# A change to a kernel

A Trainium2 kernel in raw Bass. Each change is traced through the code before it is run; then its result is given, and at the end why.

## The inputs

From the reference program:

~~~python
D_MODEL = 1024
BATCH = 1
SEQ = 512
DEPTH = 2
DEC_BATCH = 8
DEC_SEQ = 8
PAST_LEN = 4096
PAGE_SIZE = 128
HEAD_DIM = 64
HG_HEADS = 4
HG_DK = 64
HG_DV = 64
ATT_HEADS = 6
GLA_HEADS = 6
GLA_DK = 32
GLA_DV = 64
GLA_GATE_RANK = 16
GLA_TAU = 16.0
MIX_WIDTH = HG_HEADS * HG_DV + ATT_HEADS * HEAD_DIM + GLA_HEADS * GLA_DV
D_FF = 4 * D_MODEL
D_PLE = 256
ROPE_THETA = 500000.0
ROT_FRACTION = 4
DILATED_PATTERNS = ((128, 1), (512, 4), (2048, 16))
MAX_WINDOW = 2048
QUERY_BLOCK = 128
RECUR_CHUNK = 64
EPS = 1e-6
IN_SPLITS = (HG_HEADS * HG_DK, HG_HEADS * HG_DK, HG_HEADS * HG_DV, HG_HEADS * HG_DV,
             ATT_HEADS * HEAD_DIM, ATT_HEADS * HEAD_DIM, ATT_HEADS * HEAD_DIM,
             GLA_HEADS * GLA_DK, GLA_HEADS * GLA_DK, GLA_HEADS * GLA_DV, GLA_GATE_RANK, GLA_HEADS * GLA_DV)
D_IN = sum(IN_SPLITS)
kernel_name = 'hybrid_hgrn2_dilated_gla_decode_step'
_drawn_inputs = setup_inputs
def setup_inputs(seed: int = 0) -> dict:
    key = jax.random.key(seed)
    ks = jax.random.split(key, 24)
    f32 = jnp.float32
    win = min(MAX_WINDOW, PAST_LEN)
    def nrm(k, shape, scale):
        return jax.random.normal(k, shape, f32) * scale
    def gain(k, n):
        return 1.0 + 0.1 * jax.random.normal(k, (DEPTH, n), f32)
    return {
        'x_prompt': nrm(ks[0], (BATCH, SEQ, D_MODEL), 1.0),
        'x_sample': nrm(ks[1], (DEC_BATCH, DEC_SEQ, D_MODEL), 1.0),
        'state_hgrn': nrm(ks[2], (DEPTH, DEC_BATCH, HG_HEADS, HG_DK, HG_DV), 0.5),
        'state_gla': nrm(ks[3], (DEPTH, DEC_BATCH, GLA_HEADS, GLA_DK, GLA_DV), 0.5),
        'cache_k': nrm(ks[4], (DEPTH, DEC_BATCH, win, ATT_HEADS, HEAD_DIM), 1.0),
        'cache_v': nrm(ks[5], (DEPTH, DEC_BATCH, win, ATT_HEADS, HEAD_DIM), 1.0),
        'p_prompt': nrm(ks[6], (DEPTH, BATCH, SEQ, D_PLE), 1.0),
        'p_sample': nrm(ks[7], (DEPTH, DEC_BATCH, DEC_SEQ, D_PLE), 1.0),
        'norm_pre_mix': gain(ks[8], D_MODEL),
        'w_in': nrm(ks[9], (DEPTH, D_MODEL, D_IN), D_MODEL ** -0.5),
        'hgrn_lb': nrm(ks[10], (DEPTH, HG_HEADS * HG_DK), 0.5),
        'hgrn_norm': gain(ks[11], HG_HEADS * HG_DV),
        'attn_norm': gain(ks[12], ATT_HEADS * HEAD_DIM),
        'gla_w_gate2': nrm(ks[13], (DEPTH, GLA_GATE_RANK, GLA_HEADS * GLA_DK), GLA_GATE_RANK ** -0.5),
        'gla_b_gate': nrm(ks[14], (DEPTH, GLA_HEADS * GLA_DK), 0.1),
        'gla_norm': gain(ks[15], GLA_HEADS * GLA_DV),
        'w_out': nrm(ks[16], (DEPTH, MIX_WIDTH, D_MODEL), MIX_WIDTH ** -0.5),
        'norm_post_mix': gain(ks[17], D_MODEL),
        'norm_pre_mlp': gain(ks[18], D_MODEL),
        'w_up': nrm(ks[19], (DEPTH, D_MODEL, D_FF), D_MODEL ** -0.5),
        'w_down': nrm(ks[20], (DEPTH, D_FF, D_MODEL), D_FF ** -0.5),
        'norm_post_mlp': gain(ks[21], D_MODEL),
        'w_ple_gate': nrm(ks[22], (DEPTH, D_MODEL, D_MODEL), D_MODEL ** -0.5),
        'w_ple': nrm(ks[23], (DEPTH, D_PLE, D_MODEL), D_PLE ** -0.5),
    }
def setup_inputs(seed=0):
    import zlib
    import numpy as np
    out = dict(_drawn_inputs(seed))
    spreads = {}
    factors = {}
    for name, (base, spread) in spreads.items():
        noise = np.random.default_rng([zlib.crc32(name.encode()), seed]).standard_normal(out[name].shape)
        drawn = base * np.exp(spread * noise) if base else spread * noise
        out[name] = __import__('jax').numpy.asarray(drawn.astype(out[name].dtype))
    for name, factor in factors.items():
        out[name] = (out[name] * factor).astype(out[name].dtype)
    return out
~~~

## The kernel

This version passes the check below. Parts that the changes do not touch are left out, as marked.

~~~python
import math
from contextlib import ExitStack
import numpy as np
import concourse.bass as bass
from concourse import mybir
from concourse.alu_op_type import AluOpType as ALU
F32 = mybir.dt.float32
F32R = mybir.dt.float32r
U32 = mybir.dt.uint32
ACT = mybir.ActivationFunctionType
AX_X = mybir.AxisListType.X
P = 128
D_MODEL, DEPTH = 1024, 2
SEQ, DEC_BATCH, DEC_SEQ = 512, 8, 8
NEW = DEC_BATCH * DEC_SEQ
T = SEQ + NEW
HALF = T // 2
KT = D_MODEL // P
# ... lines 19 to 23 left out
TT = SEQ // P
# ... lines 25 to 32 left out
ROUNDS, ACROSS = 3, 4
# ... lines 34 to 43 left out
IN1 = ["hf0", "hf1", "gq1", "hq0", "hq1", "gq0", "gk0", "gk1"]
# ... lines 45 to 53 left out
RAW = 4
SPLITS = 3
FIRST = 2
SPLIT = list(range(FIRST, R_PLE)) + list(range(R_UP, UNITS))
HEADS = 10
HEAD_AT = [(0, 0, 64), (0, 64, 64), (1, 0, 64), (1, 64, 64)] + \
# ... lines 60 to 64 left out
SMALL = [l for l, h in enumerate(LEVELS) if 2 * h <= DEC_SEQ]
LIN = (["sum_pre", "hf0", "hf1", "gq1", "hq0", "z0", "z1", "hq1", "gq0", "gk0", "gk1"]
# ... lines 67 to 70 left out
Q = {name: i for i, name in enumerate(LIN)}
assert len(Q) == len(LIN)
SIDE = [f"ple{n}" for n in range(KT)] + [f"down{c}{n}" for c in range(CHUNKS) for n in range(KT)]
D = {name: i for i, name in enumerate(SIDE)}
NORMS = ["sum_pre", "sum_att", "sum_mix", "sum_mlp", "sum_down"]
# ... lines 76 to 81 stand in the diff
def slot_of(r):
    return r % RAW
def former(r):
    return max((q for q in range(r) if slot_of(q) == slot_of(r)), default=None)
# ... lines 86 to 88 left out
C_COS = 4 * P
C_SIN = C_COS + T
# ... lines 91 to 94 left out
C_NBIAS = C_SBIAS + KEYS
C_SCALE = C_NBIAS + ROUNDS * NEW
C_EPS = C_SCALE + 1
C_END = C_EPS + 1
C_RESET = C_END
W_PRE, W_MIX, W_MLP, W_DOWN, W_O = 0, 8, 16, 24, 32
# ... lines 101 to 103 left out
W_G2 = 47
W_END = W_G2 + 2 * P
# ... lines 106 to 113 left out
    read = np.concatenate([j[wide], j[j >= WIN - 512]])
# ... lines 115 to 158 left out
        self.eng, self.sem, self.up, self.n = eng, sem, up, at(sem, 0)[1]
# ... lines 160 to 167 left out
def build(nc, x_t, consts, params, w_first, p_t, s0_in, w_units, ck, cv,
          y_out, kp_out, kn_out, vp_out, vn_out, ck_out, cv_out, sp_out, ss_out):
    with ExitStack() as ctx:
        def sb(name, cols):
            return ctx.enter_context(nc.sbuf_tensor(name, [P, cols], F32))
# ... lines 173 to 179 left out
        h_sb = sb("h", KT * T)
# ... lines 181 to 184 left out
        raw_sb = sb("raw", RAW * 1024)
        con = sb("con", C_END)
        par = sb("par", W_END)
# ... lines 188 to 190 left out
        H = h_sb[:, :].rearrange("p (k t) -> p k t", k=KT)
# ... lines 192 to 194 left out
        IDENT, ONES = con[:, C_IDENT:C_IDENT + P], con[:, C_ONES:C_ONES + P]
        HEADSUM, ROT = con[:, C_HEADSUM:C_HEADSUM + P], con[:, C_ROT:C_ROT + P]
        COS, SIN = con[:, C_COS:C_COS + T], con[:, C_SIN:C_SIN + T]
        EPS_C = con[:, C_EPS:C_EPS + 1]
        NMAX, SUM, REC = small[:, 0:4], small[:, 4:8], small[:, 8:12]
        NMAXS, SUMS, RECS = small[:, 12:15], small[:, 15:16], small[:, 16:18]
        LB, OMLB, LBT = small[:, 20:22], small[:, 22:24], small[:, 24:32]
        RSTOK, RSP = small[:, 32:32 + TT + 1], rsp_sb[:, :]
# ... lines 203 to 209 stand in the diff
        xn_hi, xn_split = ctx.enter_context(nc.semaphore("xn_hi")), ctx.enter_context(nc.semaphore("xn_split"))
        w0_hi, w0_split = ctx.enter_context(nc.semaphore("w0_hi")), ctx.enter_context(nc.semaphore("w0_split"))
        s_table = ctx.enter_context(nc.semaphore("s_table"))
        s_par0 = ctx.enter_context(nc.semaphore("s_par0"))
        s_w0 = [ctx.enter_context(nc.semaphore(f"s_w0_{i}")) for i in range(RAW)]
# ... lines 215 to 223 left out
        lin_mm, lin_ev = sem("lin_mm"), sem("lin_ev")
# ... lines 225 to 255 left out
        total_of, before = {}, {}
        def up(s, n):
            total_of[s.num] = total_of.get(s.num, 0) + n
            return s, n
        def at(s, n):
            return s, before.get(s.num, 0) + n
        def used_up(r):
# ... lines 263 to 266 left out
            if r < R_OUT:
                return lin_mm, Q[IN2[r - R_IN2]] + 1
            if r < R_PLE:
                return lin_mm, Q[f"out{r - R_OUT}"] + 1
            if r < R_UP:
                return side_mm, D[f"ple{4 * (r - R_PLE) + 3}"] + 1
            if r < R_GATE:
                c, j = divmod(r - R_UP, 2 * KT)
                return (lin_mm, Q[f"up{c * KT + j}"] + 1) if j < KT else (side_mm, D[f"down{c}{j - KT}"] + 1)
            return lin_mm, Q[f"gate{r - R_GATE}"] + 1
        def freed(r):
# ... lines 278 to 284 stand in the diff
            if 2 * h <= DEC_SEQ:
                v = tile.rearrange("p r (n w) -> p (r n) w", w=2 * h)
                n = 4 * T // (2 * h)
# ... lines 288 to 295 left out
            if sample:
                return tile[:, :, SEQ:T].rearrange("p r (n w) -> p r n w", w=DEC_SEQ)
            return tile[:, :, 0:SEQ].rearrange("p r (n w) -> p r n w", w=CH)
        def v_cols(h):
            return 64 * h
        block = ctx.enter_context(nc.Block())
        @block.sync
        def _(sp):
            def pair_of_tiles(i):
                sp.dma_start(h_sb[:, 2 * i * T:2 * (i + 1) * T], x_t[:, 2 * i * T:2 * (i + 1) * T]).then_inc(*up(s_x[i], 16))
            def first_unit(i):
                sp.dma_start(raw_sb[:, i * 1024:(i + 1) * 1024], w_first[0, i * P:(i + 1) * P, :]).then_inc(*up(s_w0[i], 16))
# ... lines 308 to 318 stand in the diff
            sp.dma_start(con[:, C_COS:C_SCALE], consts[:, C_COS:C_SCALE]).then_inc(*up(s_rest, 16))
        mixer = ctx
        arena_at = here()
        arena = mixer.enter_context(nc.sbuf_tensor("arena", [P, 16640], F32))
        tail_at = here()
        tail = mixer.enter_context(nc.sbuf_tensor("tail", [P, 12544], F32))
        more_at = here()
        more_sb = mixer.enter_context(nc.sbuf_tensor("more", [P, 4096], F32))
        def part_at(name, where, cols):
            return nc.alloc_sbuf_tensor_at(name, [P, cols], F32R, offset=where)
        xnh_sb, xnl_sb = part_at("xn_hi_part", x_at, KT * T), part_at("xn_lo_part", h_at, KT * T)
        NH, NL = (v[:, :].rearrange("p (k t) -> p k t", k=KT) for v in (xnh_sb, xnl_sb))
        win_sb = [part_at(f"win_part{i}", at_, 2048) for i, at_ in
                  enumerate((more_at, more_at + 8192, tail_at + 4 * 3200, arena_at + 4 * 12032, arena_at + 4 * 14080))]
        SQ_FIRST = arena[:, 4608:4608 + KT * T].rearrange("p (k t) -> p k t", k=KT)
        def next_hi(act, k):
            nc.scalar.activation(NH[:, k], H[:, k], ACT.Copy, scale=par[:, W_PRE + k:W_PRE + k + 1]).then_inc(*up(xn_hi, 1))
        def next_lo(dve, k, at_layer):
            dve.wait_ge(xn_hi, KT * at_layer + k + 1)
            nc.vector.scalar_tensor_tensor(NL[:, k], H[:, k], par[:, W_PRE + k:W_PRE + k + 1], NH[:, k].bitcast(F32),
                                           ALU.mult, ALU.subtract).then_inc(*up(xn_split, 1))
        def first_hi(act, i, at_layer):
            act.wait_ge(s_w0[i], 16 * (at_layer + 1))
            nc.scalar.activation(win_sb[3 + i][:, 0:1024], raw_sb[:, i * 1024:(i + 1) * 1024], ACT.Copy).then_inc(*up(w0_hi, 1))
        def first_lo(dve, i, at_layer):
            dve.wait_ge(w0_hi, FIRST * at_layer + i + 1)
            nc.vector.tensor_tensor(win_sb[3 + i][:, 1024:2048], raw_sb[:, i * 1024:(i + 1) * 1024],
                                    win_sb[3 + i][:, 0:1024].bitcast(F32), ALU.subtract).then_inc(*up(w0_split, 1))
        def add_square(dve, k, at_layer, squares):
            dve.wait_ge(sq_pre, KT * at_layer + k + 1)
# ... lines 349 to 383 stand in the diff
                names = "abcde"[:len(dram.shape) - 1]
                return dram[layer:layer + 1].rearrange(f"l {' '.join(names)} -> (l {names[0]}) {' '.join(names[1:])}")
            def copy_cache(pool, b):
# ... lines 387 to 390 left out
            def parts(name, where, cols):
                return nc.alloc_sbuf_tensor_at(f"{name}{layer}", [P, cols], F32R, offset=where)
# ... lines 393 to 402 left out
            I_GATE = I_UP + 2 * FT
# ... lines 404 to 409 left out
            Q4, K4 = area(0, 4 * T, 4), area(4 * T, 4 * T, 4)
# ... lines 411 to 434 left out
            def w_hi_part(i):
                return win_sb[w_slot(i)][:, 0:1024]
            def w_lo_part(i):
                return win_sb[w_slot(i)][:, 1024:2048]
# ... lines 439 to 474 left out
            def _(sp):
# ... lines 476 to 544 left out
            def _(pool):
# ... lines 546 to 556 left out
                def pre_scale(i):
                    pool.wait_ge(*at(lin_ev, Q[IN2[i]] + 1))
                    nc.gpsimd.tensor_tensor(proj[IN2[i]], proj[IN2[i]], RSP, ALU.mult).then_inc(*up(pre_scaled, 1))
                for h in range(HEADS):
# ... lines 561 to 563 left out
                    if h == 0:
                        pool.wait_ge(*at(qi_ready, 1))
                        pool.wait_ge(*at(lin_ev, Q["vs1"] + 1))
# ... lines 567 to 569 left out
                    nc.gpsimd.tensor_tensor(
                        vx, V[0:NEW, TT, v_cols(h):v_cols(h) + 64].rearrange("p (a v) -> p a v", a=1).to_broadcast([NEW, DEC_BATCH, 64]),
                        con[0:NEW, C_BATCH:C_BATCH + DEC_BATCH].rearrange("p (b a) -> p b a", a=1).to_broadcast([NEW, DEC_BATCH, 64]),
                        ALU.mult).then_inc(*up(vx_ready, 1))
# ... lines 574 to 579 left out
                nc.gpsimd.tensor_tensor(GATES[:, 0:2], GATES[:, 0:2], PT_IN, ALU.mult).then_inc(*up(gate_ready, 1))
                pool.wait_ge(*at(gate_sig, 2))
                nc.gpsimd.tensor_tensor(GATES[:, 2:5], GATES[:, 2:5], LV[0][:, 0:3], ALU.mult).then_inc(*up(gate_ready, 1))
# ... lines 583 to 594 left out
            def _(pe):
                def claim(name):
                    q = Q[name]
                    if layer > 0 or q >= 2:
                        pe.wait_ge(*at(lin_ev, q - 1))
                    return pair[q % 2]
                def sum_pre():
                    ps = home("sum_pre")
                    if layer == 0:
                        pe.wait_ge(s_con, 32)
                    pe.wait_ge(acc_pre, (KT - 1) * (layer + 1))
                    for tt in range(TT + 1):
                        t = slice(tt * P, (tt + 1) * P) if tt < TT else slice(T - P, T)
                        nc.tensor.matmul(ps[:, 1, HALF + tt:HALF + tt + 1], RSP[:, t], ONES[:, 0:1], start=True, stop=True)
                    for half in range(2):
                        mm = nc.tensor.matmul(ps[:, half, 0:HALF], ONES, RSP[:, half * HALF:(half + 1) * HALF],
                                              start=True, stop=True)
                    mm.then_inc(*up(lin_mm, 1))
                def steps(ps, wh, wl, k):
                    cols = slice(k * P, (k + 1) * P)
                    for half in range(2):
                        out, t = ps[:, half, 0:HALF], slice(half * HALF, (half + 1) * HALF)
                        nc.tensor.matmul(out, wh[:, cols], XH[:, k, t], start=k == 0, stop=False)
# ... lines 618 to 657 stand in the diff
                        i = R_V + 4 * g + j
                        pe.wait_ge(*at(w_split, SPLIT.index(i) + 1))
                        for tt in (TT, 0, 1, 2, 3):
                            if g > 0 and j == 0 and tt < TT:
                                pe.wait_ge(*at(v_ev, tt + 1))
                            out = ps[:, 0, :] if tt == TT else bank[4 + tt]
                            t = slice(tt * P, (tt + 1) * P) if tt < TT else slice(T - P, T)
                            for k2 in range(2):
                                k, w = 2 * j + k2, slice(512 * k2, 512 * k2 + 512)
                                wh, wl = w_hi_part(i)[:, w], w_lo_part(i)[:, w]
# ... lines 668 to 670 left out
                            if tt == TT and j == 3:
                                mm.then_inc(*up(lin_mm, 1))
                        mm.then_inc(*up(v_used, 1))
                def project(n, lo=0, hi=6 * KT):
# ... lines 675 to 688 left out
                    if hi == 6 * KT:
                        mm.then_inc(*up(lin_mm, 1))
                def total(name, lhsT, tiles, ready):
                    ps = claim(name)
# ... lines 693 to 697 left out
                    mm.then_inc(*up(lin_mm, 1))
# ... lines 699 to 742 left out
                def sample_states(r):
# ... lines 744 to 747 left out
                    for h in range(HEADS):
                        if HEAD_AT[h][0] == r:
                            _, row, n = HEAD_AT[h]
# ... lines 751 to 1010 left out
            def _(act):
# ... lines 1012 to 1015 left out
                def evac(name, dst, func=ACT.Copy, **kw):
                    act.wait_ge(*at(lin_mm, Q[name] + 1))
                    A(two(dst), home(name)[:, :, 0:HALF], func, **kw).then_inc(*up(lin_ev, 1))
                def leading(dst, src, done):
                    return A(dst, src, ACT.Copy).then_inc(*up(done, 1))
                def split_w(i):
                    if i < RAW:
                        act.wait_ge(*at(s_w0[i], 0))
                    else:
                        act.wait_ge(*at(w_landed[slot_of(i)], 16 * loads(i)))
                    if w_former(i) is not None:
                        act.wait_ge(*at(*used_up(w_former(i))))
                    leading(w_hi_part(i), raw(i), w_hi)
                if layer > 0:
                    act.wait_ge(*at(lin_mm, 0))
                split_w(2)
# ... lines 1032 to 1037 stand in the diff
                A(RSTOK, home("sum_pre")[:, 1, HALF:HALF + TT + 1], ACT.Ln, scale=1.0 / D_MODEL, bias=EPS_C).then_inc(*up(rst_ln, 1))
                A(two(RSP), home("sum_pre")[:, :, 0:HALF], ACT.Ln, scale=1.0 / D_MODEL, bias=EPS_C).then_inc(*up(lin_ev, 1))
                act.wait_ge(*at(lin_ev, Q["sum_pre"] + 1))
                A(RSP, RSP, ACT.Exp, scale=-0.5).then_inc(*up(rs_ready, 1))
                act.wait_ge(*at(rst_ln, 1))
                A(RSTOK, RSTOK, ACT.Exp, scale=-0.5).then_inc(*up(rst_ln, 1))
# ... lines 1044 to 1046 left out
                act.wait_ge(*at(lin_ev, Q["hf1"] + 1))
# ... lines 1048 to 1050 left out
                act.wait_ge(*at(s_par0, 0))
                act.wait_ge(*at(lin_ev, Q["z0"]))
# ... lines 1053 to 1055 left out
                act.wait_ge(*at(lin_ev, Q["z1"] + 1))
# ... lines 1057 to 1072 left out
                for g in range(2):
                    act.wait_ge(*at(v_used, 4 * (g + 1)))
                    if g == 0:
                        act.wait_ge(*at(rst_ln, 2))
                        act.wait_ge(*at(lin_ev, Q["vs0"]))
                    A(V[0:NEW, TT, 512 * g:512 * g + 512], pair[Q[f"vs{g}"] % 2][P - NEW:P, 0, :], ACT.Copy,
                      scale=RSTOK[P - NEW:P, TT:TT + 1]).then_inc(*up(lin_ev, 1))
                    for tt in range(TT):
                        A(V[:, tt, 512 * g:512 * g + 512], bank[4 + tt], ACT.Copy, scale=RSTOK[:, tt:tt + 1]).then_inc(*up(v_ev, 1))
# ... lines 1082 to 1086 left out
                def rstd(name, dst, scale):
                    act.wait_ge(*at(lin_mm, Q[name] + 1))
                    A(two(dst), pair[Q[name] % 2][:, :, 0:HALF], ACT.Ln, scale=scale, bias=EPS_C).then_inc(*up(lin_ev, 1))
                    act.wait_ge(*at(lin_ev, Q[name] + 1))
                    A(dst, dst, ACT.Exp, scale=-0.5).then_inc(*up(rs_ready, 1))
                def kd_turned(tt):
                    m = P if tt < TT else NEW
                    act.wait_ge(*at(kdt_mm, tt + 1))
                    A(KDT[0:m, tt], bank[4 + tt % 2][0:m, :], ACT.Copy).then_inc(*up(kdt_ev, 1))
# ... lines 1096 to 1186 left out
                for u in range(len(COUPLES)):
# ... lines 1188 to 1200 left out
                    for i in range(2 * u, min(2 * u + 2, 5)):
                        A(SQO[i], SQO[i], ACT.Exp, scale=-0.5).then_inc(*up(rso_ready, 1))
# ... lines 1203 to 1217 left out
                A(SQA[:, :, SEQ:T], X[:, 2:5, SEQ:T], ACT.Square).then_inc(*up(sqa, 1))
# ... lines 1219 to 1223 left out
            def _(dve):
# ... lines 1225 to 1228 left out
                def split_w(i):
                    dve.wait_ge(*at(w_hi, SPLIT.index(i) + 1))
                    remainder(w_lo_part(i), raw(i), w_hi_part(i), w_split)
                def two(ap):
                    return ap.rearrange("p (a t) -> p a t", a=2)
                def evac(name, factor=None):
                    dve.wait_ge(*at(lin_mm, Q[name] + 1))
                    src, dst = home(name)[:, :, 0:HALF], two(proj[name])
                    ins = tt_(dst, src, two(RSP), ALU.mult) if factor is None else stt(dst, src, factor, two(RSP), ALU.mult, ALU.mult)
                    ins.then_inc(*up(lin_ev, 1))
                dve.wait_ge(*at(s_par0, 0))
                st.step(tt_(LBT[:, 0:2], par[:, W_LB:W_LB + 2], par[:, W_LB + 2:W_LB + 4], ALU.max))
                st.mark(tt_(LBT[:, 2:4], par[:, W_LB:W_LB + 2], LBT[:, 0:2], ALU.subtract))
# ... lines 1242 to 1247 stand in the diff
                st.step(nc.vector.reciprocal(LBT[:, 6:8], LBT[:, 6:8]))
                st.step(tt_(LBT[:, 6:8], LBT[:, 6:8], LBT[:, 4:6], ALU.mult))
                st.step(ts_(LB, LBT[:, 6:8], par[:, W_FLAG:W_FLAG + 1], None, ALU.mult))
                st.step(ts_(OMLB, LB, -1.0, 1.0, ALU.mult, ALU.add))
                split_w(4)
                dve.wait_ge(*at(rs_ready, 1))
                evac("hf0")
                evac("hf1")
                if layer == 0:
                    dve.wait_ge(s_con, 32)
# ... lines 1258 to 1264 left out
                ts_(K4[:, 0:2], f, -1.0, 1.0, ALU.mult, ALU.add).then_inc(*up(f_ready, 1))
                evac("hq0")
                split_w(6)
                split_w(7)
                dve.wait_ge(*at(lin_ev, Q["hq1"]))
                evac("hq1")
                dve.wait_ge(*at(z_log, 1))
                st.step(stt(LV[0][:, 2:4], LV[1][:, 0:2], 0.0, LV[1][:, 2:4], ALU.min, ALU.subtract))
                st.step(ts_(LV[0][:, 2:4], LV[0][:, 2:4], 1.0 / 16, None, ALU.mult))
                split_w(8)
# ... lines 1275 to 1283 stand in the diff
                    tt_(chunks_of(LV[0], s), last_of(B, s).to_broadcast(shape), chunks_of(B, s),
                        ALU.subtract).then_inc(*up(kd_diff, 1))
                evac("gk0")
                split_w(10)
                evac("gk1")
# ... lines 1289 to 1293 left out
                dve.wait_ge(*at(lin_ev, Q["gk1"] + 1))
                tt_(LV[0], LV[0], K4, ALU.mult).then_inc(*up(kd_ready, 1))
                tt_(QI, Q4, LV[1], ALU.mult).then_inc(*up(qi_ready, 1))
# ... lines 1297 to 1301 left out
                for c in range(NC):
                    add = bank[4 + c % 4][:, 0:256].rearrange("p (r v) -> p r v", r=4)
# ... lines 1304 to 1314 left out
                for r in range(4):
# ... lines 1316 to 1320 left out
                    tt_(s, s, bank[6 + r % 2][0:n, :].rearrange("p (b v) -> p b v", v=64), ALU.add).then_inc(*up(us_ev, 1))
# ... lines 1322 to 1329 left out
                def scale(l):
# ... lines 1331 to 1335 left out
                    tt_(d1, d1, blocks(Q4, h, 1)[0], ALU.mult).then_inc(*up(lv_ready, 1))
                def rotate(i):
# ... lines 1338 to 1342 left out
                    tt_(ROTQK[:, i], ROTQK[:, i], ROTMP[i % 2], ALU.add).then_inc(*up(rot_ready, 1))
# ... lines 1344 to 1507 left out
            def _(sp):
                for r in range(R_OUT + RAW, UNITS):
                    if r == R_OUT + RAW + 3:
                        sp.wait_ge(*at(lin_mm, Q[f"out{AHEAD - 1}"] + 1))
                        sp.dma_start(h_sb[:, :], x_t if layer == 0 else y_out).then_inc(*up(h_back, 16))
                    wait_freed(sp, former(r), layer)
                    sp.dma_start(raw(r), of_layer(w_units)[r * P:(r + 1) * P, :]).then_inc(*up(w_landed[slot_of(r)], 16))
                def store(k):
                    sp.wait_ge(*at(z_used, k + 1))
                    if layer > 0 or k >= 2:
                        sp.wait_ge(*at(h_saved[k % 2], 16 * (k // 2)))
                    sp.dma_start(y_out[:, k * T:(k + 1) * T], H[:, k]).then_inc(*up(h_saved[k % 2], 16))
                last_in = sorted(max(r for r in range(UNITS) if slot_of(r) == i) for i in range(RAW))
                if layer + 1 < DEPTH:
                    sp.dma_start(con[:, C_COS:C_BIAS], consts[:, C_COS:C_BIAS]).then_inc(*up(s_table, 16))
                    sp.wait_ge(*at(y_normed, 3 * KT))
                    sp.dma_start(par[:, :], params[layer + 1:layer + 2].rearrange("l p n -> (l p) n")).then_inc(*up(s_par0, 16))
                for k in range(KT):
                    if layer + 1 < DEPTH and 1 <= k <= RAW:
                        i = slot_of(last_in[k - 1])
                        sp.wait_ge(*at(*freed(last_in[k - 1])))
                        sp.dma_start(raw_sb[:, i * 1024:(i + 1) * 1024],
                                     w_first[layer + 1:layer + 2].rearrange("l p n -> (l p) n")[i * P:(i + 1) * P, :]
                                     ).then_inc(*up(s_w0[i], 16))
                    store(k)
            @block.gpsimd
            def _(pool):
                for b in range(2, DEC_BATCH):
                    pool.wait_ge(*at(lin_mm, Q[f"up{5 * (b - 2)}"] + 1))
                    copy_cache(pool, b)
            @block.tensor
            def _(pe):
# ... lines 1540 to 1552 left out
                def claim(name):
                    q = Q[name]
                    pe.wait_ge(*at(lin_ev, q - 1))
                    return pair[q % 2]
# ... lines 1557 to 1581 left out
                def total(name, ready):
                    ps = pair[3] if name == "sum_mlp" else claim(name)
# ... lines 1584 to 1600 left out
                for j in range(AHEAD, KT):
                    ps = claim(f"out{j}")
# ... lines 1603 to 1612 left out
                def ple(n):
# ... lines 1614 to 1616 left out
                    ps = claim_side(f"ple{n}")
# ... lines 1618 to 1659 left out
                for j, name in enumerate(lasts):
                    if j == 2:
                        claim_side(name)
                    ps, i = pair[2 + D[name] % 2], I_GATE - LAST + j
# ... lines 1664 to 1692 left out
            def _(act):
# ... lines 1694 to 1698 left out
                def split_w(i):
                    if i < len(SPLIT):
                        r = SPLIT[i]
                        act.wait_ge(*at(w_landed[slot_of(r)], 16 * loads(r)))
                        if i == I_GATE:
                            act.wait_ge(*at(side_mm, KT))
                        elif i >= I_OUT + AHEAD + SPLITS:
                            act.wait_ge(*at(*used_up(SPLIT[w_former(i)])))
                        leading(w_part(wh_sb, i), raw(r), w_hi)
# ... lines 1708 to 1724 left out
                for k in range(KT):
                    name = f"out{k}"
                    act.wait_ge(*at(lin_mm, Q[name] + 1))
                    ps = home(name)[:, :, 0:HALF]
# ... lines 1729 to 1769 left out
                def square_half(j, half):
# ... lines 1771 to 1778 left out
                    A(part(TMP[n % 2], half), part(Y[:, n], half), ACT.Square).then_inc(*up(sq_down, 1))
                def rstd_half(half, read, done):
                    A(part(RS, half), home("sum_down")[:, half, 0:HALF], ACT.Ln, scale=1.0 / D_MODEL, bias=EPS_C).then_inc(*up(read[0], 1))
                    act.wait_ge(*at(*read))
                    A(part(RS, half), part(RS, half), ACT.Exp, scale=-0.5).then_inc(*up(done, 1))
# ... lines 1784 to 1790 left out
                for m in range(2 * KT):
# ... lines 1792 to 1802 left out
                    if m == 6:
                        act.wait_ge(*at(lin_mm, Q["sum_down"] + 1))
                        rstd_half(1, (lin_ev, Q["sum_down"] + 1), rs_ready)
                def square_new(k):
                    act.wait_ge(*at(z_used, k + 1))
                    if k >= 3:
                        act.wait_ge(acc_pre, (KT - 1) * (layer + 1) + k - 2)
                    A(RSP if k == 0 else SQN[k % 2], H[:, k], ACT.Square).then_inc(*up(sq_pre, 1))
                    if k == 0:
                        act.wait_ge(s_par0, 16 * (layer + 2))
                    next_hi(act, k)
                for k in range(KT):
# ... lines 1815 to 1817 left out
                    act.wait_ge(*at(lin_mm, Q[name] + 1))
                    A(two(TMP[k % 2]), home(name)[:, :, 0:HALF], ACT.Sigmoid).then_inc(*up(lin_ev, 1))
                    if k >= 1:
# ... lines 1821 to 1828 stand in the diff
            def _(dve):
                st = Steps(dve, dve_steps_b, up, at)
                tt_, stt = nc.vector.tensor_tensor, nc.vector.scalar_tensor_tensor
                def remainder(dst, src, hi, done):
                    return tt_(dst, src, hi.bitcast(F32), ALU.subtract).then_inc(*up(done, 1))
                def split_w(i):
                    if i < len(SPLIT):
                        dve.wait_ge(*at(w_hi, i + 1))
                        remainder(w_part(wl_sb, i), raw(SPLIT[i]), w_part(wh_sb, i), w_split)
# ... lines 1838 to 1854 left out
                def normed(k, w):
                    return stt(Y[:, k], Y[:, k], par[:, w + k:w + k + 1], RS, ALU.mult, ALU.mult).then_inc(*up(y_normed, 1))
                def add_residual(k, n, ready):
                    dve.wait_ge(*at(y_normed, n + 1))
                    tt_(H[:, k], H[:, k], Y[:, k], ALU.add).then_inc(*up(ready, 1))
                dve.wait_ge(*at(h_back, 16))
                for k in range(KT + 3):
# ... lines 1862 to 1865 left out
                    if 2 <= k <= KT + 1:
                        j = k - 2
                        dve.wait_ge(*at(x_hi, KT + j + 1))
                        stt(XL[:, j], H[:, j], par[:, W_MLP + j:W_MLP + j + 1], XH[:, j].bitcast(F32),
                            ALU.mult, ALU.subtract).then_inc(*up(x_split, 1))
                    if k >= 4:
# ... lines 1872 to 1875 left out
                        tt_(ACC, Y[:, 0] if j == 1 else ACC, Y[:, j], ALU.add).then_inc(*up(acc_ready if j == KT - 1 else acc_h, 1))
# ... lines 1877 to 1879 left out
                for c in range(CHUNKS):
                    for j in range(KT):
                        g, i = c * KT + j, I_UP + 2 * KT * c + j
                        t = TMP[g % 2]
                        dve.wait_ge(*at(lin_mm, Q[f"up{g}"] + 1))
                        stt(two(t), home(f"up{g}")[:, :, 0:HALF], 0.0, two(RS), ALU.max, ALU.mult).then_inc(*up(lin_ev, 1))
# ... lines 1886 to 1909 left out
                def accumulate_half(j, half):
# ... lines 1911 to 1913 left out
                    tt_(part(ACC, half), part(ACC, half), part(TMP[n % 2], half), ALU.add).then_inc(*up(acc_down, 1))
# ... lines 1915 to 1925 left out
                for m in range(2 * KT + 2):
                    if m < 2 * KT:
# ... lines 1928 to 1931 left out
                        stt(y, y, par[:, W_DOWN + k:W_DOWN + k + 1], part(RS, half), ALU.mult, ALU.mult).then_inc(*up(y_normed, 1))
                    if 1 <= m <= 2 * KT:
# ... lines 1934 to 1936 left out
                        tt_(h, h, part(Y[:, k], half), ALU.add).then_inc(*up(h_down, 1))
# ... lines 1938 to 1956 left out
                def next_tile(k):
                    dve.wait_ge(*at(h_saved[k % 2], 16 * (k // 2 + 1)))
                    dve.wait_ge(sq_pre, KT * (layer + 1) + k + 1)
# ... lines 1960 to 1962 left out
                for k in range(KT):
                    if k >= 1:
                        split_w(I_GATE + k + SPLITS)
                    dve.wait_ge(*at(lin_ev, Q["gate%d" % k] + 1))
                    if k == 0:
                        dve.wait_ge(*at(x_split, 4 * KT))
                    st.step(tt_(TMP[k % 2], TMP[k % 2], PL[k], ALU.mult))
                    tt_(H[:, k], H[:, k], TMP[k % 2], ALU.add).then_inc(*up(z_used, 1))
                    if layer + 1 < DEPTH:
# ... lines 1972 to 1979 stand in the diff
                    next_tile(KT - 1)
        before.update(total_of)
        @block.sync
        def _(sp):
            for s in h_saved:
                sp.wait_ge(*at(s, 0))
            sp.wait_ge(*at(copied, 0))
IN_SPLITS = (256, 256, 256, 256, 384, 384, 384, 192, 192, 384, 16, 384)
IN_NAMES = ("hq", "hf", "hi", "hg", "aq", "ak", "av", "gq", "gk", "gv", "lr", "gr")
def kernel(**inputs):
# ... lines 1990 to 2002 left out
    par = np.zeros((DEPTH + 1, P, W_END), f)
# ... lines 2004 to 2011 left out
        tile_cols["gq0"], tile_cols["gk0"] = cols["gq"][:P], cols["gk"][:P]
        tile_cols["gq1"] = np.concatenate([cols["gq"][P:], cols["lr"]])
# ... lines 2014 to 2031 left out
        up, down = units(a["w_up"][l]), units(a["w_down"][l]).reshape(KT, CHUNKS, P, 1024)
# ... lines 2033 to 2092 left out
    sp = r["sp_out"].reshape(DEPTH, P, 1, 4, 64)
# ... lines 2094 to 2109 left out
~~~

## The check

Each version is built for the chip and then run in the instruction-level simulator with its race detector on. The run must end, and the outputs must be finite and agree with the reference within bounds. A version can fail by a data race, a semaphore race, a deadlock, NaN or inf, wrong values, a read of memory that it has not written, or a refusal by the build. The simulator fills memory that was never written with NaN and refuses most reads of bytes that still belong to an earlier tile.

## Change 1, to the kernel above

~~~diff
--- before.py
+++ after.py
@@ -76,6 +76,11 @@
 TOGETHER = 3
 BEHIND = (0, 1, 3)
 APART = ("gq1", "out1", "up2", "gate2")
+FIRST_STEPS = [[(0, 0), (0, 1), (0, 2), (0, 3), (1, 0), (0, 4), (1, 1), (0, 5), (2, 0), (1, 2), (0, 6), (2, 1), (1, 3),
+                (2, 2), (1, 4), (2, 3), (1, 5), (2, 4), (1, 6), (2, 5), (0, 7), (1, 7), (2, 6), (2, 7)],
+               [(u, k) for u in range(2) for k in range(6)] + [(u, k) for u in range(2) for k in (6, 7)]
+               + [(2, k) for k in range(KT)]]
+SUM_AT = [19, 12]
 LAST = 3
 XORDER = [0, 1, 5, 6, 7, 2, 3, 4]
 EARLY, AHEAD = 5, 2
@@ -203,7 +208,7 @@
         pair = [ctx.enter_context(nc.psum_tensor(f"pair{i}", [P, 2, 512], F32)) for i in range(4)]
         bank = [pair[i // 2][:, i % 2] for i in range(8)]
         def home(name):
-            return pair[3 if name == "sum_pre" else 2 if name in APART else Q[name] % 2]
+            return pair[3 if name in ("sum_pre", "z1") else 2 if name in APART or name == "z0" else Q[name] % 2]
         s_con, s_rest = ctx.enter_context(nc.semaphore("s_con")), ctx.enter_context(nc.semaphore("s_rest"))
         s_x = [ctx.enter_context(nc.semaphore(f"s_x{i}")) for i in range(KT // 2)]
         sq_pre, acc_pre = ctx.enter_context(nc.semaphore("sq_pre")), ctx.enter_context(nc.semaphore("acc_pre"))
@@ -278,7 +283,7 @@
             return (w_split, SPLIT.index(r) + 1) if r in SPLIT else used_up(r)
         def wait_freed(sp, r, at_layer):
             if r < FIRST:
-                sp.wait_ge(w0_split, FIRST * at_layer + r + 1)
+                sp.wait_ge(w0_split, 1 + FIRST * at_layer + r + 1)
             else:
                 sp.wait_ge(*at(*freed(r)))
         def blocks(tile, h, half):
@@ -308,11 +313,12 @@
             sp.dma_start(par[:, :], params[0]).then_inc(*up(s_par0, 16))
             first_unit(0)
             pair_of_tiles(0)
+            sp.wait_ge(s_par0, 16)
             pair_of_tiles(1)
             first_unit(1)
             pair_of_tiles(2)
+            first_unit(2)
             pair_of_tiles(3)
-            first_unit(2)
             sp.dma_start(con[:, 0:C_COS], consts[:, 0:C_COS]).then_inc(*up(s_con, 16))
             sp.dma_start(con[:, C_SCALE:C_END], consts[:, C_SCALE:C_END]).then_inc(*up(s_con, 16))
             first_unit(3)
@@ -349,35 +355,37 @@
             if k >= 2:
                 dve.wait_ge(acc_pre, (KT - 1) * at_layer + k - 1)
             nc.vector.tensor_tensor(RSP, squares(0) if k == 1 else RSP, squares(k), ALU.add).then_inc(*up(acc_pre, 1))
-        @block.gpsimd
-        def _(pool):
-            for k in range(KT):
-                if k % 2 == 0:
-                    pool.wait_ge(s_x[k // 2], 16)
-                nc.gpsimd.tensor_tensor(SQ_FIRST[:, k], H[:, k], H[:, k], ALU.mult).then_inc(*up(sq_pre, 1))
+        WARM = arena[:, 4 * T:4 * T + P + HALF]
+        def square_first(k):
+            nc.scalar.activation(SQ_FIRST[:, k], H[:, k], ACT.Square).then_inc(*up(sq_pre, 1))
         @block.scalar
         def _(act):
             nc.scalar.preload_act_table_set("natural_log_exp_and_others")
             act.wait_ge(s_par0, 16)
-            for k in range(KT):
-                if k == 0:
-                    first_hi(act, 0, 0)
+            first_hi(act, 0, 0)
+            for k in range(6):
                 if k % 2 == 0:
                     act.wait_ge(s_x[k // 2], 16)
                 next_hi(act, k)
                 if k == 3:
                     first_hi(act, 1, 0)
+            for k in range(2):
+                square_first(k)
         @block.vector
         def _(dve):
+            nc.vector.memset(WARM, 0.0).then_inc(*up(w0_split, 1))
             dve.wait_ge(s_par0, 16)
             first_lo(dve, 0, 0)
-            for k in range(KT):
-                dve.wait_ge(sq_pre, k + 1)
+            for k in range(6):
                 next_lo(dve, k, 0)
                 if k == 3:
                     first_lo(dve, 1, 0)
-                if k >= 1:
-                    add_square(dve, k, 0, lambda j: SQ_FIRST[:, j])
+            add_square(dve, 1, 0, lambda j: SQ_FIRST[:, j])
+        @block.tensor
+        def _(pe):
+            pe.wait_ge(w0_split, 1)
+            for _ in range(8):
+                nc.tensor.matmul(home("sum_pre")[:, 0, 0:HALF], WARM[:, 0:P], WARM[:, P:P + HALF], start=True, stop=True)
         for layer in range(DEPTH):
             before.update(total_of)
             def of_layer(dram, *rest):
@@ -618,40 +626,42 @@
                         nc.tensor.matmul(out, wh[:, cols], XL[:, k, t], start=False, stop=False)
                         mm = nc.tensor.matmul(out, wl[:, cols], XH[:, k, t], start=False, stop=k == KT - 1)
                     return mm
-                for s in range(KT + BEHIND[-1]):
-                    if s == KT - 2:
+                begun = set()
+                for n, (u, k) in enumerate(FIRST_STEPS[layer]):
+                    if n == SUM_AT[layer]:
                         sum_pre()
-                    if s < KT:
-                        pe.wait_ge(xn_split, KT * layer + s + 1)
-                    for u, lag in enumerate(BEHIND):
-                        if s == lag and u < FIRST:
-                            if layer > 0:
-                                pe.wait_ge(*at(lin_ev, u - 1))
-                            pe.wait_ge(w0_split, FIRST * layer + u + 1)
-                        elif s == lag:
+                    if u not in begun:
+                        begun.add(u)
+                        if layer > 0:
+                            pe.wait_ge(*at(lin_ev, u - 1))
+                        if u < FIRST:
+                            pe.wait_ge(w0_split, 1 + FIRST * layer + u + 1)
+                        else:
                             pe.wait_ge(*at(w_split, u - FIRST + 1))
-                        if 0 <= s - lag < KT:
-                            mm = steps(home(IN1[u]), w_hi_part(u), w_lo_part(u), s - lag)
-                            if s - lag == KT - 1:
-                                mm.then_inc(*up(lin_mm, 1))
+                    pe.wait_ge(xn_split, KT * layer + k + 1)
+                    mm = steps(home(IN1[u]), w_hi_part(u), w_lo_part(u), k)
+                    if k == KT - 1:
+                        mm.then_inc(*up(lin_mm, 1))
                 for i, name in enumerate(IN1):
                     if i < TOGETHER:
                         continue
-                    ps = claim(name)
+                    if name == "hq1":
+                        pe.wait_ge(*at(s_par0, 0))
+                        pe.wait_ge(*at(lin_ev, Q["gq1"] + 1))
+                        ps = home(name)
+                    else:
+                        ps = claim(name)
                     pe.wait_ge(*at(w_split, SPLIT.index(i) + 1))
                     wh, wl = w_hi_part(i), w_lo_part(i)
                     for k in range(KT):
                         mm = steps(ps, wh, wl, k)
+                        if name == "hq1" and 1 <= k <= 4:
+                            z, half = divmod(k - 1, 2)
+                            mz = nc.tensor.matmul(home(f"z{z}")[:, half, 0:HALF], par[64:80, W_G2 + P * z:W_G2 + P * (z + 1)],
+                                                  Q4[64:80, 3, half * HALF:(half + 1) * HALF], start=True, stop=True)
+                            if half == 1:
+                                mz.then_inc(*up(lin_mm, 1))
                     mm.then_inc(*up(lin_mm, 1))
-                    if name == "hq0":
-                        pe.wait_ge(*at(s_par0, 0))
-                        pe.wait_ge(*at(lin_ev, Q["gq1"] + 1))
-                        for z in range(2):
-                            ps = claim(f"z{z}")
-                            for half in range(2):
-                                mm = nc.tensor.matmul(ps[:, half, 0:HALF], par[64:80, W_G2 + P * z:W_G2 + P * (z + 1)],
-                                                      Q4[64:80, 3, half * HALF:(half + 1) * HALF], start=True, stop=True)
-                            mm.then_inc(*up(lin_mm, 1))
                 for g in range(2):
                     ps = claim(f"vs{g}")
                     for j in range(4):
@@ -1032,6 +1042,11 @@
                 if layer > 0:
                     nc.scalar.preload_act_table_set("natural_log_exp_and_others")
                 else:
+                    act.wait_ge(s_x[3], 16)
+                    next_hi(act, 6)
+                    next_hi(act, 7)
+                    for k in range(2, KT):
+                        square_first(k)
                     act.wait_ge(s_con, 32)
                 split_w(3)
                 act.wait_ge(*at(lin_mm, Q["sum_pre"] + 1))
@@ -1242,6 +1257,11 @@
                 tt_(LBT[:, 4:6], par[:, W_LB + 2:W_LB + 4], LBT[:, 0:2], ALU.subtract).then_inc(*up(lb_exp, 1))
                 st.after(st.n)
                 split_w(2)
+                if layer == 0:
+                    next_lo(dve, 6, 0)
+                    next_lo(dve, 7, 0)
+                    for k in range(2, KT):
+                        add_square(dve, k, 0, lambda j: SQ_FIRST[:, j])
                 split_w(3)
                 dve.wait_ge(*at(lb_exp, 2))
                 st.step(tt_(LBT[:, 6:8], LBT[:, 2:4], LBT[:, 4:6], ALU.add))
@@ -1275,9 +1295,10 @@
                 dve.wait_ge(*at(s_reset, 16))
                 dve.wait_ge(*at(g_ready, 1))
                 for r in range(4):
+                    if r == 2:
+                        evac("gq0", 32.0 ** -0.5)
+                        split_w(9)
                     nc.vector.tensor_tensor_scan(B[:, r], RESET, LV[0][:, r], 0.0, ALU.mult, ALU.add).then_inc(*up(b_ready, 1))
-                evac("gq0", 32.0 ** -0.5)
-                split_w(9)
                 dve.wait_ge(*at(b_ready, 4))
                 for s in range(2):
                     shape = [P, 4, NC, CH] if s == 0 else [P, 4, DEC_BATCH, DEC_SEQ]
@@ -1821,8 +1842,8 @@
                         split_w(I_GATE + k + SPLITS)
                         if layer + 1 < DEPTH:
                             square_new(k - 1)
-                    if k >= KT - FIRST and layer + 1 < DEPTH:
-                        first_hi(act, k - KT + FIRST, layer + 1)
+                    if 5 <= k < 5 + FIRST and layer + 1 < DEPTH:
+                        first_hi(act, k - 5, layer + 1)
                 if layer + 1 < DEPTH:
                     square_new(KT - 1)
             @block.vector
@@ -1972,8 +1993,8 @@
                         if k >= 2:
                             add_square(dve, k - 1, layer + 1, squares)
                             next_tile(k - 2)
-                        if k >= KT - FIRST:
-                            first_lo(dve, k - KT + FIRST, layer + 1)
+                        if 5 <= k < 5 + FIRST:
+                            first_lo(dve, k - 5, layer + 1)
                 if layer + 1 < DEPTH:
                     add_square(dve, KT - 1, layer + 1, squares)
                     next_tile(KT - 2)
~~~

### Trace

1. The diff by hunk.
- Constants: adds `FIRST_STEPS` and `SUM_AT`.
- `home`: z0 goes to pair 2, z1 to pair 3.
- `wait_freed` and the PE waits on `w0_split` gain 1.
- Sync queue: a wait on `s_par0`, and `first_unit(2)` before pair 3.
- Prologue: the Pool squaring block is removed. `square_first` on ScalarE writes `SQ_FIRST`, a `WARM` memset and eight matmuls are added, and hi and lo tiles run 0 to 5, with 6 and 7 moved into layer 0.
- PE: the first units follow the table, and the z matmuls sit inside hq1.
- VectorE: gq0 moves between scans.
- Layer end: `first_hi` and `first_lo` move to k = 5, 6.

2. Table order. In layer 0, is sum_pre the first `lin_mm` increment? `SUM_AT[0]` = 19 puts it before entry 19, (2, 5). (0, 7) is entry 20, (1, 7) is 21 and (2, 7) is 23. So the order is sum_pre, hf0, hf1, gq1, as `LIN` has it. Each unit's k values ascend from 0 to 7, so `start=k == 0` and `stop=k == KT - 1` fall at the ends. In layer 1 the sum stands before entry 12, after both units' k = 0..5. Unit 2 starts at entry 16 and waits for `lin_ev` at before + 1, which is the evacuation of that sum. No cycle there.

3. `w0_split`. The memset makes it 1, `first_lo(0)` 2, `first_lo(1)` 3, all from VectorE. PE waits for 1+0+u+1 = 2 and 3. Layer 1's two increments make 4 and 5, and PE waits for 1+2+u+1 = 4 and 5. The printed counts agree. `wait_freed` uses the same numbers.

4. WARM. Columns 2304 to 2719 of the arena lie below `SQ_FIRST` (4608 to 9215) and the win parts (from 12032). They are written by the memset before PE reads them under `w0_split` ≥ 1. The matmul writes 288 columns of pair 3, half 0. sum_pre writes that bank later on the same PE, and the Trainium skill's TensorE page says matmuls start and complete in program order. K4 seems to cover these bytes, but VectorE's writes to it follow later `lin_mm` increments of the same PE.

5. Deadlock in layer 0? Entry 10, (0, 6), needs `xn_split` 7. That comes from `next_lo(dve, 6, 0)`, behind `split_w(2)` on VectorE, which needs `w_hi` 1. ScalarE gives that from its own `split_w(2)`, which stands before `s_x[3]` and `next_hi(act, 6)`. Entry 8, (2, 0), needs `w_split` 1, which VectorE gives earlier still. The sum needs `acc_pre` 7, which needs eight squares, all before ScalarE's wait on `s_con`. The Sync queue's only new wait is on a DMA it has already issued. The chain runs forward.

6. The removed Pool block and the waits that go with it. The old VectorE loop had:
`dve.wait_ge(sq_pre, k + 1)`
`next_lo(dve, k, 0)`
The new loop is `for k in range(6): next_lo(dve, k, 0)`. The only wait in `next_lo` itself is `dve.wait_ge(xn_hi, KT * at_layer + k + 1)`. `add_square` has its own `sq_pre` wait, so the removed one served something else. What does `next_lo` write?

7. It writes `NL[:, k]`. The binding is `xnl_sb = part_at("xn_lo_part", h_at, KT * T)`, placed with `alloc_sbuf_tensor_at` at `h_at`. The definition of `h_at` is left out, but printed lines point to the address of `h_sb`. The layer-end `next_tile(k)` waits both for `h_saved` (the store of `H[:, k]`) and for `sq_pre` at k + 1. Later `h_sb` is refilled from `x_t` or `y_out` under `h_back`, which would be needless had H survived. Both tensors are KT*T four-byte columns, so tile k of NL covers tile k of H exactly (2304 bytes per partition).

8. Who reads `H[:, k]` now? `square_first(k)` on ScalarE: `nc.scalar.activation(SQ_FIRST[:, k], H[:, k], ACT.Square)`. By hand for k = 0: ScalarE runs `first_hi` 0, then `next_hi` 0 (`xn_hi` = 1), 1, 2, 3, `first_hi` 1, `next_hi` 4, 5, and only then `square_first(0)`. VectorE, after `first_lo(0)`, needs only `xn_hi` ≥ 1 for `next_lo(0)`, and writes over `H[:, 0]` while ScalarE is still at later tiles. Nothing on ScalarE waits for `xn_split`, and nothing on VectorE waits for `sq_pre` first.

9. For k = 2..5 `square_first` runs in the layer block, after `split_w(2)`, `next_hi` 6 and 7, still further behind `next_lo(2..5)`. For k = 6, 7: `next_hi` 6 and 7 give `xn_hi` 7 and 8. `next_lo(6)` waits for 7 only, and ScalarE squares tiles 6 and 7 last. All eight tiles have an unordered ScalarE read against a VectorE write. Squares of the small remainders would also make the RMS sum nearly zero, so values would be wrong too.

10. Could `xn_hi` order it? It is incremented by the hi copy, which precedes the square on the ScalarE queue. An earlier instruction's increment says nothing of a later instruction's read. The suspicion stands.

11. z in hq1. PE waits for `lin_ev` 4 (gq1 evacuated), so pair 2 is free for z0. Pair 3's sum was evacuated before that. hq1's pair 1 last held hf0, evacuated. z0 ends at k = 2 and z1 at k = 4, before hq1's increment, matching `LIN`. The evacuation lines of z are left out.

12. gq0 between scans: PE's gq0 does not need `b_ready`, so there is no cycle. `first_hi` at k = 5 and 6 writes win parts 3 and 4 one trip earlier. What the arena tail holds then is left out. The raw loads are issued by SP trip 4, whose waits are met by VectorE trip 4, so they do arrive.

13. Weighing: the one firm fault is the lost ordering between `square_first(k)` reading `H[:, k]` and `next_lo(k)` writing NL over the same bytes. It is present on every schedule, from the prologue on, ahead of any output comparison. The wrong norm values are its consequence. The race detector is expected to stop the run on this SBUF pair first.

Verdict before the run: it fails with a data race (chance of passing: 4 in 100).

### Result

The version read memory that it had not written, or went out of bounds.

~~~text
RuntimeError: Attempt to read data for sbuf tensor h (id: 6) accessed memory that's potentially conflicting with
  - xn_lo_part_66 (line 334, 
~~~

## Trying a fix

Steps 7 to 9 found it: `h` in the message is the tensor `square_first` reads, and `xn_lo_part_66` (`line 334`, cut there) is what `next_lo` writes over it. Each `next_lo(k)` needs the count of square k; squaring directly after `next_hi(k)` supplies it early.

~~~diff
--- before.py
+++ after.py
@@ -368,8 +368,7 @@
                     act.wait_ge(s_x[k // 2], 16)
                 next_hi(act, k)
+                square_first(k)
                 if k == 3:
                     first_hi(act, 1, 0)
-            for k in range(2):
-                square_first(k)
         @block.vector
         def _(dve):
@@ -378,4 +377,5 @@
             first_lo(dve, 0, 0)
             for k in range(6):
+                dve.wait_ge(sq_pre, k + 1)
                 next_lo(dve, k, 0)
                 if k == 3:
@@ -1046,5 +1046,5 @@
                     next_hi(act, 6)
                     next_hi(act, 7)
-                    for k in range(2, KT):
+                    for k in range(6, KT):
                         square_first(k)
                     act.wait_ge(s_con, 32)
@@ -1259,5 +1259,7 @@
                 split_w(2)
                 if layer == 0:
+                    dve.wait_ge(sq_pre, 7)
                     next_lo(dve, 6, 0)
+                    dve.wait_ge(sq_pre, 8)
                     next_lo(dve, 7, 0)
                     for k in range(2, KT):
~~~

Every `next_lo(k)` of layer 0 now waits for `sq_pre` at k + 1, so tile k of `h` is read before it is overwritten. The total stays eight and the order ascends. The squares wait only for loads already issued, so no cycle arises. The remaining risk is a second fault behind the first, above all `first_hi` at k = 5 and 6, whose arena bytes depend on lines left out. Chance of passing: 77 in 100.

The patched version passed the check.

The run confirms that the kernel ends within bounds with a wait on `sq_pre` before all eight layer-0 `next_lo` calls; it was not run on a chip. The patch cures the fault. It gives up squares 0 to 5 standing behind later `next_hi` calls, and remainders running ahead of squares. `next_tile` already has its own wait. No run tests the interleaving or the move to k = 5 and 6 alone.

## Why change 1 failed

The rule comes from the stated check and the message: most reads of bytes that have passed to another tensor are refused, the one here included. An overwrite of shared bytes must therefore be ordered after the last read under the old name, and the count of an earlier instruction on the reader's queue does not show that read done. That the first square is the read refused is likely; the message does not name the reader.

Before the change `dve.wait_ge(sq_pre, k + 1)` in front of `next_lo(dve, k, 0)` protected these bytes. The Trainium skill's page "Trainium Architecture — The Big Picture" calls unsynchronised concurrent access to the same memory a real hazard, so a chip could square remainders and get a wrong norm (not run).

The trace in hindsight. Steps 6 to 10 reached the true cause. Step 13 went wrong in naming the detector: "The race detector is expected to stop the run on this SBUF pair first." It assumed that an unordered pair is always reported as a race. Step 7 had already shown two separately named tensors on the same bytes, and a read through the old name after a write through the new one is the case that the stated check mostly refuses. ScalarE's order, with five more `next_hi` and `first_hi(act, 1, 0)` between `next_hi(act, 0)` and `square_first(0)`, made the overwrite likely to come first in simulated time. That pointed to a refused read, not to a race report.

Step 9's claim that values would be wrong too holds only where the overwrite lands before the square; no run shows it. The recounts of the step table, the `w0_split` values and the WARM columns 2304 to 2719 stand, and the patched version passed with them unchanged.

To carry over. When a change removes a loop that held waits, check each removed wait for a second duty, here guarding `H` against the `NL` written over it. If the two tensors have different names on the same bytes, weigh the stale-owner refusal before the race report.
